# A change to a kernel

A Trainium2 kernel in Tile. Each change is traced through the code before it is run; then its result is given, and at the end why.

## The inputs

From the reference program:

~~~python
D_MODEL = 2048
BATCH = 1
SEQ = 512
DEPTH = 1
N_MIXERS = 2
GRID_W = 64
N_HEADS = 16
HEAD_DIM = D_MODEL // N_HEADS
WIN_H_MAX = 8
WIN_W = 16
CONV_WIDTH = 31
D_FF = 4 * D_MODEL
N_CONV_LAYERS = (DEPTH + N_MIXERS - 1) // N_MIXERS
N_NA_LAYERS = DEPTH // N_MIXERS
NORM_EPS = 1e-5
kernel_name = "hybrid_conformer_natten_encoder"
_drawn_inputs = setup_inputs
def setup_inputs(seed: int = 0) -> dict:
    key = jax.random.key(seed)
    ks = jax.random.split(key, 24)
    def nrm(k, shape, scale):
        return jax.random.normal(k, shape, jnp.float32) * scale
    d = D_MODEL
    return {
        "x": nrm(ks[0], (BATCH, SEQ, d), 1.0),
        "norm_mix_g": 1.0 + nrm(ks[1], (DEPTH, d), 0.02),
        "norm_ffn_g": 1.0 + nrm(ks[2], (DEPTH, d), 0.02),
        "final_norm_g": 1.0 + nrm(ks[3], (d,), 0.02),
        "conv_w_pw1": nrm(ks[4], (N_CONV_LAYERS, d, 2 * d), d ** -0.5),
        "conv_b_pw1": nrm(ks[5], (N_CONV_LAYERS, 2 * d), 0.02),
        "conv_w_dw": nrm(ks[6], (N_CONV_LAYERS, CONV_WIDTH, d), CONV_WIDTH ** -0.5),
        "conv_b_dw": nrm(ks[7], (N_CONV_LAYERS, d), 0.02),
        "conv_ln_g": 1.0 + nrm(ks[8], (N_CONV_LAYERS, d), 0.02),
        "conv_ln_b": nrm(ks[9], (N_CONV_LAYERS, d), 0.02),
        "conv_w_pw2": nrm(ks[10], (N_CONV_LAYERS, d, d), d ** -0.5),
        "conv_b_pw2": nrm(ks[11], (N_CONV_LAYERS, d), 0.02),
        "na_w_qkv": nrm(ks[12], (N_NA_LAYERS, d, 3 * d), d ** -0.5),
        "na_b_qkv": nrm(ks[13], (N_NA_LAYERS, 3 * d), 0.02),
        "na_rpb": nrm(ks[14], (N_NA_LAYERS, N_HEADS, 2 * WIN_H_MAX - 1, 2 * WIN_W - 1), 0.1),
        "na_w_o": nrm(ks[15], (N_NA_LAYERS, d, d), d ** -0.5),
        "na_b_o": nrm(ks[16], (N_NA_LAYERS, d), 0.02),
        "ffn_w_up": nrm(ks[17], (DEPTH, d, D_FF), d ** -0.5),
        "ffn_w_down": nrm(ks[18], (DEPTH, D_FF, d), D_FF ** -0.5),
    }
def setup_inputs(seed=0):
    import zlib
    import numpy as np
    out = dict(_drawn_inputs(seed))
    spreads = {}
    factors = {'norm_mix_g': 4.394,
     'norm_ffn_g': 3.32,
     'final_norm_g': 8.683,
     'conv_b_pw1': 4.394,
     'conv_ln_g': 4.199,
     'conv_ln_b': 4.88,
     'conv_b_pw2': 3.203,
     'conv_b_dw': 7.13}
    for name, (base, spread) in spreads.items():
        noise = np.random.default_rng([zlib.crc32(name.encode()), seed]).standard_normal(out[name].shape)
        drawn = base * np.exp(spread * noise) if base else spread * noise
        out[name] = __import__('jax').numpy.asarray(drawn.astype(out[name].dtype))
    for name, factor in factors.items():
        out[name] = (out[name] * factor).astype(out[name].dtype)
    return out
~~~

## The kernel

This version passes the check below.

~~~python
from contextlib import ExitStack
import concourse.bass as bass
import concourse.tile as tile
from concourse import mybir
from concourse.masks import make_identity
from concourse._compat import with_exitstack
F32 = mybir.dt.float32
F32R = mybir.dt.float32r
AF = mybir.ActivationFunctionType
ALU = mybir.AluOpType
PSUM = bass.MemoryType.PSUM
P = 128
T = 512
D = 2048
DFF = 8192
NK = D // P
CW = 31
HALF = CW // 2
UW = T + CW - 1
EPS = 1e-5
C_GMIX, C_GFFN, C_GFIN, C_BA, C_BG, C_BDW, C_LNG, C_LNB, C_BPW2 = (16 * i for i in range(9))
HT = T // 2
EDGE = HT + 16
WBUFS = 3
FORM_AT = {(0, 2): 6, (1, 0): 7}
FIRST_UNITS = [(u, p) for u in range(2) for p in range(3)] + [(0, 3), (1, 3)]
POOL_TAPS = [5, 5, 6, 5] * 3 + [6, 5, 9]
LAST_POOL, LAST_PE = (7, 9), (7, 8)
PE_TAPS = max(LAST_PE)
SHIFT_FROM = 2
WARM = 8
FIRST_POOL = 8
SUM_AT, SCALE_AT = (0, 15), (1, 13)
PE_AT = (2, 4)
SPLIT_AT = (1, 4)
NEXT_AT = 7
TAIL = (20, 7, 4, 2, 3)
LN_AT = ((0, 2, 2), (0, 3, 0), (0, 3, 1))
UNIT = 256
N_UNITS = DFF // UNIT
FIN_POOL = (4, 8), ()
@with_exitstack
def conformer_layer(ctx: ExitStack, tc: tile.TileContext, xT, vecs, wdw, w1, w2, wupb, wdn, outT):
    nc = tc.nc
    const = ctx.enter_context(tc.tile_pool(name="const", bufs=1))
    acts = ctx.enter_context(tc.tile_pool(name="acts", bufs=1))
    wpool = ctx.enter_context(tc.tile_pool(name="wpool", bufs=WBUFS))
    pp = ctx.enter_context(tc.tile_pool(name="pp", bufs=1, space=PSUM))
    ctx.enter_context(tc.manual_schedule(engines={mybir.EngineType.PE}))
    vec = const.tile([P, 144], F32, name="vec")
    ones = const.tile([P, P], F32, name="ones")
    nc.vector.memset(ones, 1.0)
    ident = const.tile([P, P], F32, name="ident")
    make_identity(nc, ident)
    tiny = const.tile([P, 1], F32, name="tiny")
    nc.scalar.activation(out=tiny, in_=ones[:, 0:1], func=AF.Sigmoid)
    invd = const.tile([P, 2], F32, name="invd")
    nc.vector.memset(invd[:, 0:1], 1.0 / D)
    nc.vector.memset(invd[:, 1:2], -1.0 / D)
    nmean = const.tile([P, P], F32, name="nmean")
    nc.vector.memset(nmean, -1.0 / P)
    mhalf = const.tile([P, 4], F32, name="mhalf")
    nc.vector.memset(mhalf, -0.5)
    slots = [acts.tile([P, 7, T], F32R, name=f"slot{i}") for i in range(5)]
    def hl(k):
        return tuple(slots[n // 7][:, n % 7, :] for n in (2 * k, 2 * k + 1))
    def col(base, k):
        return vec[:, base + k : base + k + 1]
    pieces = []
    w1v = w1.rearrange("(k p) (s c) -> p s k c", p=P, s=2)
    for k in range(0, NK, 2):
        pieces.append((w1v[:, :, k : k + 2, 0 : 2 * P], [P, 2, 2, 2 * P]))
    for j in range(2, NK):
        for k in range(0, NK, 4):
            pieces.append((w1v[:, :, k : k + 4, j * P : (j + 1) * P], [P, 2, 4, P]))
    n_p1 = len(pieces)
    def wide(w, r0, c0):
        pieces.append((w[r0 : r0 + 2 * P, c0 : c0 + 512].rearrange("(k p) c -> p k c", p=P), [P, 2, 512]))
    for g in range(4):
        for k in range(0, NK, 2):
            wide(w2, k * P, g * 512)
    BLOCKS = [P, 2, 4, P]
    piece_of = {}
    def up_piece(u, p):
        piece_of[u, p] = len(pieces)
        pieces.append((wupb[u, p], BLOCKS))
    def down_pieces(units):
        for g in range(4):
            for u in units:
                wide(wdn, u * UNIT, g * 512)
    jobs = [("up", FIRST_UNITS)]
    for u in range(2, N_UNITS):
        jobs.append(("up", [(u, p) for p in range(4)]))
        if u % 2 == 0 and 2 <= u < N_UNITS - 2:
            jobs.append(("down", (u - 2, u - 1)))
    jobs.append(("down", tuple(range(N_UNITS - 4, N_UNITS))))
    for kind, what in jobs:
        if kind == "up":
            for u, p in what:
                up_piece(u, p)
        else:
            down_pieces(what)
    raws, prepped = {}, {}
    state = {"raw": 0, "prep": 0}
    def fetch(upto):
        while state["raw"] < min(upto, len(pieces)):
            i = state["raw"]
            src, shape = pieces[i]
            r = wtile(i, "wr", F32)
            if i < n_p1:
                for s in range(2):
                    nc.sync.dma_start(out=r[:, s], in_=src[:, s])
            elif shape is BLOCKS:
                nc.sync.dma_start(out=r.rearrange("p a b c -> p (a b c)"), in_=src)
            else:
                nc.sync.dma_start(out=r, in_=src)
            raws[i] = r
            state["raw"] += 1
    def home(i, tag):
        if i == n_p1 and tag != "wr":
            return ph1, tag, 1
        if (i < n_p1 and i % 4 == 3) or i == n_p1 + 4:
            return ph1, tag + "4", 1
        return wpool, tag, WBUFS
    def wtile(i, tag, dtype, shape=None):
        pool, tag, bufs = home(i, tag)
        return pool.tile(shape or pieces[i][1], dtype, tag=tag, name=f"{tag}{i}", bufs=bufs)
    def split_hi(i):
        r = raws[i]
        if i == len(pieces) - 1:
            prepped[i] = slots[1][:, 0:2], slots[1][:, 2:4]
        else:
            prepped[i] = wtile(i, "wh", F32R), wtile(i, "wl", F32R)
        nc.scalar.copy(out=prepped[i][0], in_=r)
    def split_lo(i, eng):
        r = raws.pop(i)
        hi, lo = prepped[i]
        eng.tensor_tensor(out=lo, in0=r, in1=hi.bitcast(F32), op=ALU.subtract)
    def split_blocks(i):
        r = raws.pop(i)
        s = wpool.tile(BLOCKS, F32, tag="ws", name=f"ws{i}", bufs=2)
        hr, hs = (wpool.tile([P, 2, n, P], F32R, tag="wh", name=f"wh{i}_{n}", bufs=WBUFS) for n in (3, 4))
        lr, ls = (wpool.tile([P, 2, n, P], F32R, tag="wl", name=f"wl{i}_{n}", bufs=WBUFS) for n in (3, 4))
        prepped[i] = (hr, lr), (hs, ls)
        nc.scalar.copy(out=hr, in_=r[:, :, 1:4])
        nc.vector.tensor_tensor(
            out=s[:, :, 0:2], in0=r[:, :, 1:3], in1=r[:, :, 0:1].to_broadcast([P, 2, 2, P]), op=ALU.add
        )
        nc.vector.tensor_add(out=s[:, :, 2], in0=s[:, :, 0], in1=r[:, :, 2])
        nc.vector.tensor_add(out=s[:, :, 3], in0=s[:, :, 2], in1=r[:, :, 3])
        nc.vector.tensor_tensor(out=lr, in0=r[:, :, 1:4], in1=hr.bitcast(F32), op=ALU.subtract)
        nc.scalar.copy(out=hs, in_=s)
        nc.vector.tensor_tensor(out=ls, in0=s, in1=hs.bitcast(F32), op=ALU.subtract)
    def prep(upto):
        fetch(upto + 2)
        while state["prep"] < min(upto, len(pieces)):
            i = state["prep"]
            state["prep"] += 1
            if pieces[i][1] is BLOCKS:
                split_blocks(i)
                continue
            split_hi(i)
            split_lo(i, nc.gpsimd if FIRST_POOL <= i < n_p1 else nc.vector)
    def mm3(out, wh, wl, xh, xl, start, stop, **kw):
        nc.tensor.matmul(out, lhsT=wh, rhs=xh, start=start, stop=False, **kw)
        nc.tensor.matmul(out, lhsT=wh, rhs=xl, start=False, stop=False, **kw)
        nc.tensor.matmul(out, lhsT=wl, rhs=xh, start=False, stop=stop, **kw)
    banks_of = {"mm": 4, "x": 3, "y": 1}
    def bank(tag, name):
        return pp.tile([P, T], F32, tag=tag, name=name, bufs=banks_of[tag])
    def diag(r, name, pool):
        n = r.shape[1]
        tag, bufs = ("diag", 2) if pool is ph1 else ("z", 3)
        dg = pool.tile([P, 4, P], F32, tag=tag, name=f"dg_{name}", bufs=bufs)[:, 0:n]
        nc.vector.tensor_tensor(
            out=dg,
            in0=ident[:, None, :].to_broadcast([P, n, P]),
            in1=r[:, :, None].to_broadcast([P, n, P]),
            op=ALU.mult,
        )
        return dg
    def spread(dg, out, start=True):
        nc.tensor.matmul(
            out, lhsT=ones, rhs=dg.rearrange("p a b -> p (a b)"), start=start, stop=True, skip_group_check=True
        )
        return out
    def colsum(b, c0, parts, t0, n, first, last, neg=0):
        for i, part in enumerate(parts):
            for t in range(n):
                nc.tensor.matmul(
                    b[:, c0 + t : c0 + t + 1],
                    lhsT=part[:, t0 + t * P : t0 + (t + 1) * P],
                    rhs=invd[:, neg : neg + 1],
                    start=first and i == 0 and t == 0,
                    stop=last and i == len(parts) - 1,
                    skip_group_check=True,
                )
    def rms_scale(b, name, pool, n=4):
        ms = pool.tile([P, n], F32, tag=f"ms{n}", name=f"ms_{name}", bufs=2)
        nc.vector.tensor_scalar_add(out=ms, in0=b[:, 0:n], scalar1=EPS)
        r = pool.tile([P, n], F32, tag=f"rr{n}", name=f"rr_{name}", bufs=2)
        nc.gpsimd.tensor_tensor(out=r, in0=ms, in1=mhalf[:, 0:n], op=ALU.pow)
        return diag(r, name, pool)
    p1 = ExitStack()
    ph1 = p1.enter_context(tc.tile_pool(name="ph1", bufs=2, reuse_waits="tile"))
    warm = bank("y", "warm")
    for _ in range(WARM):
        nc.tensor.matmul(warm[:, 0:P], lhsT=ones, rhs=ones, start=True, stop=True)
    xg = [ph1.tile([P, 4, T], F32, tag=f"v{g}", name=f"x{g}", bufs=1) for g in range(4)]
    def load_x(k, n=1):
        nc.sync.dma_start(
            out=xg[k // 4][:, k % 4 : k % 4 + n, :],
            in_=xT[k * P : (k + n) * P].rearrange("(k p) t -> p k t", p=P),
        )
    nc.scalar.dma_start(out=vec, in_=vecs)
    for i in range(8):
        raws[i] = wtile(i, "wr", F32)
        prepped[i] = wtile(i, "wh", F32R), wtile(i, "wl", F32R)
        if i < 2:
            for kk in range(2):
                load_x(2 * i + kk)
                nc.sync.dma_start(out=raws[i][:, :, kk], in_=pieces[i][0][:, :, kk])
        else:
            for s in range(2):
                nc.sync.dma_start(out=raws[i][:, s], in_=pieces[i][0][:, s])
            load_x(2 * i, 2)
    state["raw"] = state["prep"] = 8
    wd = ph1.tile([P, NK, CW], F32, name="wd", bufs=1)
    nc.sync.dma_start(out=wd, in_=wdw)
    ubuf = [ph1.tile([P, UW], F32, tag=f"u{i}", name=f"u{i}", bufs=1) for i in range(3)]
    for u in ubuf:
        nc.gpsimd.memset(u[:, 0:HALF], 0.0)
        nc.gpsimd.memset(u[:, HALF + T : UW], 0.0)
    def x_of(k):
        return xg[k // 4][:, k % 4, :]
    def split_scaled(k, src, g):
        hi, lo = hl(k)
        nc.scalar.activation(out=hi, in_=src, func=AF.Copy, scale=g)
        nc.vector.scalar_tensor_tensor(
            out=lo, in0=src, scalar=g, in1=hi.bitcast(F32), op0=ALU.mult, op1=ALU.subtract
        )
        return hi, lo
    ah, al = [None] * NK, [None] * NK
    ssp = bank("x", "ssx")
    ss = ph1.tile([P, T], F32, tag="S", name="ss", bufs=1)
    sqx = {}
    def square_x(k):
        sqx[k] = ph1.tile([P, T], F32, tag=("sq", "vt")[len(sqx) % 2], name=f"sqx{k}")
        nc.scalar.activation(out=sqx[k], in_=x_of(k), func=AF.Square)
    def add_x(k):
        if k == 0:
            nc.vector.tensor_copy(out=ssp, in_=sqx[k])
        else:
            nc.vector.tensor_add(out=ss if k == NK - 1 else ssp, in0=sqx[k], in1=ssp)
    ordered = {mybir.EngineType.DVE, mybir.EngineType.Activation, mybir.EngineType.Pool}
    with tc.manual_schedule(engines=ordered):
        for k in range(NK):
            ah[k], al[k] = split_scaled(k, x_of(k), col(C_GMIX, k))
            i, kk = divmod(k, 2)
            if i < 2 or kk == 0:
                part = slice(kk, kk + 1 + (i > 1))
                r, (hi, lo) = raws[i][:, :, part], prepped[i]
                nc.scalar.copy(out=hi[:, :, part], in_=r)
                nc.vector.tensor_tensor(
                    out=lo[:, :, part], in0=r, in1=hi[:, :, part].bitcast(F32), op=ALU.subtract
                )
            square_x(k)
            if k:
                add_x(k - 1)
        add_x(NK - 1)
    for i in range(8):
        raws.pop(i)
    def pw1(j, t0=0, n=T, more=False, hooks=None):
        pa, pg = bank("mm", f"pa{j}_{t0}")[:, 0:n], bank("mm", f"pg{j}_{t0}")[:, 0:n]
        for k in range(0, NK, 4):
            i = 4 * j + k // 4
            prep(min(i + 4, n_p1))
            wh, wl = prepped[i] if more else prepped.pop(i)
            for kk in range(4):
                if hooks and k + kk in hooks:
                    hooks[k + kk]()
                xh, xl = ah[k + kk][:, t0 : t0 + n], al[k + kk][:, t0 : t0 + n]
                for s, b in ((0, pa), (1, pg)):
                    mm3(b, wh[:, s, kk], wl[:, s, kk], xh, xl, k + kk == 0, k + kk == NK - 1)
        return pa, pg
    def first_pairs(hooks):
        banks = [[bank("mm", f"p{a}{j}") for a in "ag"] for j in range(2)]
        steps = [(j, k) for k in range(12) for j in range(2)] + [(j, k) for j in range(2) for k in range(12, NK)]
        for j, k in steps:
            if k % 4 == 0 and k >= 4:
                prep(8 + k // 4 - (1 - j if k < 12 else 0))
            if (j, k) in hooks:
                hooks[j, k]()
            wh, wl = prepped[k // 2]
            c = slice(j * P, (j + 1) * P)
            for w, x, stop in ((wh, ah[k], False), (wh, al[k], False), (wl, ah[k], k == NK - 1)):
                for s in range(2):
                    nc.tensor.matmul(
                        banks[j][s], lhsT=w[:, s, k % 2, c], rhs=x, start=k == 0 and x is ah[k] and w is wh, stop=stop
                    )
        for i in range(8):
            prepped.pop(i)
        return banks
    vg = [None] * 4
    box = {}
    def glu(j, pa, pg, t0=0):
        n = pa.shape[1]
        r = box["rmix"][:, t0 : t0 + n]
        tg = ph1.tile([P, T], F32, tag="tg", name=f"tg{j}_{t0}", bufs=1)[:, 0:n]
        nc.vector.tensor_mul(out=tg, in0=pg, in1=r)
        nc.scalar.activation(out=tg, in_=tg, func=AF.Sigmoid, bias=col(C_BG, j))
        ta = ph1.tile([P, T], F32, tag="ta", name=f"ta{j}_{t0}", bufs=1)[:, 0:n]
        nc.vector.tensor_mul(out=ta, in0=pa, in1=r)
        nc.vector.scalar_tensor_tensor(
            out=ubuf[j % 3][:, HALF + t0 : HALF + t0 + n],
            in0=ta,
            scalar=col(C_BA, j),
            in1=tg,
            op0=ALU.add,
            op1=ALU.mult,
        )
    def conv_parts(j, npool, t0=0, n=T, npe=0):
        u = ubuf[j % 3][:, t0 : t0 + n + CW - 1]
        vt = ph1.tile([P, T], F32, tag="vt", name=f"vt{j}_{t0}")[:, 0:n]
        if t0 == 0:
            box["chain"] = [bank("x", f"acc{j}_{i}") for i in range(2)]
        chain = [b[:, t0 : t0 + n] for b in box["chain"]]
        end = CW - npe
        pc = []
        def on_pool(c):
            pm = ph1.tile([P, T], F32, tag="pm", name=f"pm{j}_{t0}_{c}", bufs=3)[:, 0:n]
            if c == 0:
                nc.scalar.activation(
                    out=pm, in_=u[:, 0:n], func=AF.Identity, scale=wd[:, j, 0:1], bias=col(C_BDW, j)
                )
                pc.append(pm)
                return
            nc.scalar.activation(out=pm, in_=u[:, c : c + n], func=AF.Copy, scale=wd[:, j, c : c + 1])
            pn = ph1.tile([P, T], F32, tag="pc", name=f"pc{j}_{t0}_{c}")[:, 0:n]
            nc.gpsimd.tensor_add(out=pn, in0=pc[-1], in1=pm)
            pc.append(pn)
        def on_vector(c):
            acc = chain[(c - npool) % 2]
            src = acc
            if c == npool and j >= SHIFT_FROM:
                src = box["kb"][:, t0 : t0 + n]
            elif c < npool + 2:
                w = wd[:, j, c : c + 1]
                if n == T:
                    nc.scalar.activation(out=acc, in_=u[:, c : c + n], func=AF.Copy, scale=w)
                else:
                    nc.vector.tensor_scalar_mul(out=acc, in0=u[:, c : c + n], scalar1=w)
                return
            nc.vector.scalar_tensor_tensor(
                out=acc if c < end - 1 else vt,
                in0=u[:, c : c + n],
                scalar=wd[:, j, c : c + 1],
                in1=src,
                op0=ALU.mult,
                op1=ALU.add,
            )
        def join():
            nc.vector.tensor_add(out=vt, in0=vt, in1=chain[(end - npool) % 2])
        return on_pool, on_vector, join, vt, pc
    def conv(j, npool):
        on_pool, on_vector, join, vt, pc = conv_parts(j, npool)
        for c in range(npool):
            on_pool(c)
        on_vector(npool + 1)
        for c in (npool, *range(npool + 2, CW)):
            on_vector(c)
        join()
        if j % 4 == 0:
            vg[j // 4] = ph1.tile([P, 4, T], F32, tag=f"v{j // 4}", name=f"v{j // 4}", bufs=1)
        nc.gpsimd.tensor_add(out=vg[j // 4][:, j % 4], in0=vt, in1=pc[-1])
    def conv_pe(acce, t0, n, i0, i1, npe):
        u = ubuf[(NK - 1) % 3]
        for i in range(i0, i1):
            c = CW - 1 - i
            nc.tensor.matmul(
                acce[:, t0 : t0 + n],
                lhsT=box["dgw"][:, i],
                rhs=u[:, t0 + c : t0 + c + n],
                start=i == 0,
                stop=i == npe - 1,
                skip_group_check=True,
            )
    def shift():
        box["kb"] = bank("y", "kb")
        nc.tensor.matmul(box["kb"], lhsT=nmean, rhs=vg[0][:, 0, :], start=True, stop=True)
    def sums(j):
        v = vg[j // 4][:, j % 4, :]
        if j < SHIFT_FROM:
            nc.vector.tensor_add(out=v, in0=v, in1=box["kb"])
        sq = ph1.tile([P, T], F32, tag="sq", name=f"sq{j}")
        nc.scalar.activation(out=sq, in_=v, func=AF.Square)
        box[j] = (v, sq)
        if j == NK - 2:
            return
        if j == 0:
            box["S"] = ph1.tile([P, T], F32, tag="S", name="S", bufs=1)
            box["Q"] = ph1.tile([P, T], F32, tag="Q", name="Q", bufs=1)
            nc.gpsimd.tensor_copy(out=box["S"], in_=v)
            nc.gpsimd.tensor_copy(out=box["Q"], in_=sq)
        else:
            nc.gpsimd.tensor_add(out=box["S"], in0=box["S"], in1=v)
            nc.gpsimd.tensor_add(out=box["Q"], in0=box["Q"], in1=sq)
    def x_sum():
        with tc.high_priority():
            b = bank("x", "cs_mix")
            colsum(b, 0, [ss], 0, 4, True, True)
            box["dg"] = rms_scale(b, "mix", ph1)
    def x_scale():
        with tc.high_priority():
            box["rmix"] = ph1.tile([P, T], F32, name="rmix", bufs=1)
            nc.scalar.copy(out=box["rmix"], in_=spread(box["dg"], bank("x", "sp_mix")))
    held = first_pairs({SUM_AT: x_sum, SCALE_AT: x_scale})
    for j in range(2):
        glu(j, *held[j])
    conv(0, POOL_TAPS[0])
    for j in range(2, NK - 1):
        banks = pw1(j)
        glu(j, *banks)
        if j == 3:
            shift()
            for i in range(2):
                sums(i)
        if j >= 2:
            conv(j - 1, POOL_TAPS[j - 1])
            if j >= 3:
                sums(j - 1)
        if j == NK - 3:
            box["dgw"] = ph1.tile([P, PE_TAPS, P], F32, tag="xn", name="dgw", bufs=1)
            for i in range(PE_TAPS):
                c = CW - 1 - i
                nc.scalar.activation(out=box["dgw"][:, i], in_=ident, func=AF.Copy, scale=wd[:, NK - 1, c : c + 1])
    last = NK - 1
    halves = (slice(0, HT), slice(HT, T))
    banks_a = pw1(last, 0, EDGE, more=True)
    fetch(n_p1 + 5)
    state["prep"] = n_p1 + 5
    split_hi(n_p1)
    split_lo(n_p1, nc.vector)
    glu(last, *banks_a)
    conv(last - 1, POOL_TAPS[last - 1])
    sums(last - 1)
    banks_b = pw1(last, HT, HT)
    S, Q = box["S"], box["Q"]
    sqlast = ph1.tile([P, T], F32, tag="sq", name="sqlast")
    vlast = vg[last // 4][:, last % 4]
    mus = ph1.tile([P, T], F32, name="mus", bufs=1)
    sh, sl = zip(*(hl(k) for k in range(NK)))
    st = [{}, {}]
    def ln_sums(h):
        t0 = HT * h
        colsum(cols, 4 * h, [S, box[last - 1][0]], t0, 2, h == 0, False, 1)
        colsum(cols, 4 * h + 2, [Q, box[last - 1][1]], t0, 2, False, False)
    def ln_last(h):
        t0 = HT * h
        colsum(cols, 4 * h, [vlast], t0, 2, False, True, 1)
        colsum(cols, 4 * h + 2, [sqlast], t0, 2, False, True)
    def ln_square(h):
        nc.scalar.activation(out=sqlast[:, halves[h]], in_=vlast[:, halves[h]], func=AF.Square)
    def ln_diag_mean(h):
        st[h]["dm"] = diag(cols[:, 4 * h : 4 * h + 2], f"mu{h}", ph1)
    def ln_mean(h):
        b = rstd[:, 0:HT]
        spread(st[h]["dm"], b, h == 1)
        nc.scalar.copy(out=mus[:, halves[h]], in_=b)
    def ln_m2(h):
        st[h]["m2"] = ph1.tile([P, 2], F32, name=f"m2{h}", bufs=1)
        nc.scalar.activation(out=st[h]["m2"], in_=cols[:, 4 * h : 4 * h + 2], func=AF.Square)
    def ln_var(h):
        st[h]["var"] = ph1.tile([P, 2], F32, name=f"var{h}", bufs=1)
        nc.vector.tensor_sub(out=st[h]["var"], in0=cols[:, 4 * h + 2 : 4 * h + 4], in1=st[h]["m2"])
    def ln_guard(h):
        v = st[h]["var"]
        nc.vector.tensor_scalar(out=v, in0=v, scalar1=0.0, scalar2=EPS, op0=ALU.max, op1=ALU.add)
    def ln_power(h):
        st[h]["r"] = ph1.tile([P, 2], F32, name=f"lnr{h}", bufs=1)
        nc.gpsimd.tensor_tensor(out=st[h]["r"], in0=st[h]["var"], in1=mhalf[:, 0:2], op=ALU.pow)
    def ln_diag_scale(h):
        st[h]["dr"] = diag(st[h]["r"], f"lnr{h}", ph1)
    def ln_scale(h):
        spread(st[h]["dr"], scale_of[h], h == 1)
    tmp = {}
    def ln_a(k, h):
        t = ph1.tile([P, T], F32, tag=("pc", "tg")[k % 2], name=f"lt{k}_{h}", bufs=2 - k % 2)[:, 0:HT]
        nc.gpsimd.tensor_add(out=t, in0=vg[k // 4][:, k % 4, halves[h]], in1=mus[:, halves[h]])
        tmp["t", k, h] = t
    def ln_b(k, h):
        t = ph1.tile([P, T], F32, tag=("vt", "ta")[k % 2], name=f"lu{k}_{h}", bufs=2 - k % 2)[:, 0:HT]
        nc.vector.tensor_mul(out=t, in0=tmp["t", k, h], in1=scale_of[h])
        s = ph1.tile([P, HT], F32, tag="ls", name=f"ls{k}_{h}")
        nc.scalar.activation(out=s, in_=t, func=AF.Silu, scale=col(C_LNG, k), bias=col(C_LNB, k))
        nc.scalar.copy(out=sh[k][:, halves[h]], in_=s)
        tmp["s", k, h] = s
    def ln_c(k, h):
        nc.vector.tensor_sub(
            out=sl[k][:, halves[h]], in0=tmp["s", k, h], in1=sh[k][:, halves[h]].bitcast(F32)
        )
    def ln(k):
        t = ph1.tile([P, T], F32, tag="pc", name=f"lt{k}")
        nc.gpsimd.tensor_add(out=t, in0=vg[k // 4][:, k % 4], in1=mus)
        t2 = ph1.tile([P, T], F32, tag="vt", name=f"lu{k}")
        for h in range(2):
            nc.vector.tensor_mul(out=t2[:, halves[h]], in0=t[:, halves[h]], in1=scale_of[h])
        s = ph1.tile([P, T], F32, tag="pm", name=f"ls{k}", bufs=3)
        nc.scalar.activation(out=s, in_=t2, func=AF.Silu, scale=col(C_LNG, k), bias=col(C_LNB, k))
        nc.scalar.copy(out=sh[k], in_=s)
        nc.vector.tensor_sub(out=sl[k], in0=s, in1=sh[k].bitcast(F32))
    with tc.manual_schedule(engines=ordered):
        acc0, rstd = bank("mm", "acce0"), bank("x", "acce1")
        npool, npe = LAST_POOL[0], LAST_PE[0]
        on_pool, on_vector, join, vt, pc = conv_parts(last, npool, 0, HT, npe)
        npool1, npe1 = LAST_POOL[1], LAST_PE[1]
        on_pool1, on_vector1, join1, vt1, pc1 = conv_parts(last, npool1, HT, HT, npe1)
        taps = list(range(npool1, CW - npe1))
        def some(n):
            for _ in range(n):
                if taps:
                    on_vector1(taps.pop(0))
        for c in range(npool):
            on_pool(c)
            if c in SPLIT_AT:
                split_hi(n_p1 + 1 + SPLIT_AT.index(c))
        for c in range(npool, TAIL[0]):
            on_vector(c)
        conv_pe(acc0, 0, HT, 0, npe, npe)
        glu(last, *(b[:, EDGE - HT : HT] for b in banks_b), EDGE)
        some(1)
        cols = bank("y", "cols")
        scale_of = cols[:, HT:T], rstd[:, HT:T]
        ln_sums(0)
        conv_pe(rstd, HT, HT, 0, PE_AT[0], npe1)
        for c in range(TAIL[0], CW - npe - 2):
            on_vector(c)
        v = vlast[:, halves[0]]
        nc.vector.tensor_add(out=v, in0=pc[-1], in1=acc0[:, halves[0]])
        for c in range(CW - npe - 2, CW - npe):
            on_vector(c)
        join()
        nc.vector.tensor_add(out=v, in0=v, in1=vt)
        for c in range(5):
            on_pool1(c)
            if c == 2:
                split_hi(n_p1 + 3)
        ln_square(0)
        for c in range(5, TAIL[1]):
            on_pool1(c)
        some(TAIL[2])
        ln_last(0)
        conv_pe(rstd, HT, HT, PE_AT[0], PE_AT[1], npe1)
        ln_m2(0)
        ln_diag_mean(0)
        ln_var(0)
        ln_guard(0)
        ln_power(0)
        some(3)
        ln_mean(0)
        nc.scalar.activation(out=tiny, in_=ones[:, 0:1], func=AF.Silu)
        ln_diag_scale(0)
        ln_scale(0)
        conv_pe(rstd, HT, HT, PE_AT[1], npe1, npe1)
        ln_a(0, 0)
        ln_a(1, 0)
        for c in range(TAIL[1], npool1):
            on_pool1(c)
        some(TAIL[3])
        for k in range(0, 8, 2):
            if k < 6:
                ln_a(k + 2, 0)
                ln_a(k + 3, 0)
            ln_b(k, 0)
            ln_b(k + 1, 0)
            if k == 0:
                ln_sums(1)
            if k == 2:
                v = vlast[:, halves[1]]
                nc.vector.tensor_add(out=v, in0=pc1[-1], in1=rstd[:, halves[1]])
                some(99)
                ln_c(k, 0)
                join1()
                nc.vector.tensor_add(out=v, in0=v, in1=vt1)
                ln_square(1)
                ln_c(k + 1, 0)
            else:
                some(TAIL[4])
                ln_c(k, 0)
                ln_c(k + 1, 0)
            if k < 4:
                split_lo(n_p1 + 1 + k // 2, nc.vector)
        split_lo(n_p1 + 3, nc.gpsimd)
    def second_sums():
        ln_last(1)
        with tc.manual_schedule(engines=ordered):
            ln_m2(1)
            ln_diag_mean(1)
            ln_var(1)
            ln_guard(1)
            ln_power(1)
            ln_diag_scale(1)
    def second_mean():
        ln_mean(1)
    def second_scale():
        ln_scale(1)
        with tc.manual_schedule(engines=ordered):
            ln_a(0, 1)
            for k in range(8):
                if k < 7:
                    ln_a(k + 1, 1)
                ln_b(k, 1)
                if k:
                    ln_c(k - 1, 1)
                if k == NEXT_AT:
                    split_hi(n_p1 + 4)
                    split_lo(n_p1 + 4, nc.gpsimd)
            ln_c(7, 1)
        for k in range(8, NK):
            ln(k)
        p1.close()
    ng = {"n": 0}
    pi = {"i": n_p1}
    def group(nk, rows_hi, rows_lo, hooks=None, split=0):
        n = ng["n"]
        ng["n"] += 1
        banks = box["banks"] = [bank("mm" if n % 2 == 0 else "xxxy"[m], f"g{n}_{m}") for m in range(4)]
        i0 = pi["i"]
        pi["i"] += nk // 2
        spans = [(h * HT, HT, p) for h in range(2) for p in range(split)]
        spans += [(0, T, p) for p in range(split, nk // 2)]
        for t0, w, p in spans:
            prep(i0 + p + 3 if t0 or w == T else min(i0 + p + 3, i0 + split))
            wh, wl = prepped[i0 + p]
            tok = slice(t0, t0 + w)
            order = [(kk, m) for kk in range(2) for m in range(4)]
            if w < T:
                order = [(kk, m) for m in range(4) for kk in range(2)]
            for kk, m in order:
                if hooks and kk == 0 and (t0, p, m) in hooks:
                    hooks[t0, p, m]()
                k = 2 * p + kk
                c = slice(m * P, (m + 1) * P)
                mm3(
                    banks[m][:, tok],
                    wh[:, kk, c],
                    wl[:, kk, c],
                    rows_hi[k][:, tok],
                    rows_lo[k][:, tok],
                    k == 0 and t0 == 0,
                    k == nk - 1,
                    skip_group_check=split > 0,
                )
        return banks
    OF_RAW = ((3, 3, 0), (6, 0, 0), (4, 1, 0))
    OF_SUM = ((0, 3, 1), (2, 2, 1), (1, 1, 1), (5, 2, 0))
    T4_OF, blocks_of = [], {}
    def pair_operand(kt):
        if kt < 3:
            return ph2.tile([P, 7, 2, HT], F32R, tag=f"T{kt}", name=f"T{kt}", bufs=1)
        return slots[kt - 3].rearrange("p a (h t) -> p a h t", h=2)
    def form(kt, b):
        t1, t2, t3, t4, b11, b12, b21, b22 = (b[:, i] for i in range(8))
        nc.vector.tensor_sub(out=t3, in0=b12, in1=b22)
        nc.vector.tensor_sub(out=t1, in0=b22, in1=b21)
        nc.vector.scalar_tensor_tensor(out=t2, in0=t3, scalar=-1.0, in1=b21, op0=ALU.mult, op1=ALU.subtract)
        nc.vector.tensor_add(out=t4, in0=t2, in1=b11)
    def place(kt, b):
        o = pair_operand(kt)
        nc.scalar.copy(out=o[:, :, 0], in_=b[:, 0:7])
        nc.vector.tensor_tensor(out=o[:, :, 1], in0=b[:, 0:7], in1=o[:, :, 0].bitcast(F32), op=ALU.subtract)
        assert len(T4_OF) == kt
        T4_OF.append(o)
    hT = []
    Q2 = None
    for g in range(4):
        hooks = {}
        if g == 0:
            hooks = dict(zip(LN_AT, (second_sums, second_mean, second_scale)))
        if g == 3:
            hooks = {(0, 2 + 2 * i, 0): (lambda kt: lambda: place(kt, blocks_of[kt]))(3 + i) for i in range(3)}
        banks = group(NK, sh, sl, hooks, split=4 if g == 0 else 0)
        if g == 0:
            ph2 = ctx.enter_context(tc.tile_pool(name="ph2", bufs=2, reuse_waits="tile"))
            for i in range(4):
                t = ph2.tile([P, 4, T], F32, tag=f"h{i}", name=f"h{i}", bufs=1)
                nc.sync.dma_start(out=t, in_=xT[i * 4 * P : (i + 1) * 4 * P].rearrange("(k p) t -> p k t", p=P))
                hT.append(t)
            Q2 = ph2.tile([P, T], F32, tag="Q2", name="Q2", bufs=1)
        for m in range(4):
            k = 4 * g + m
            h = hT[g][:, m, :]
            nc.vector.scalar_tensor_tensor(
                out=h, in0=banks[m], scalar=col(C_BPW2, k), in1=h, op0=ALU.add, op1=ALU.add
            )
            if m % 2 == 0:
                blocks = ph2.tile([P, 8, HT], F32, tag="z", name=f"blocks{k // 2}", bufs=3)
            at = 4 + m % 2 * 2
            nc.scalar.activation(
                out=blocks[:, at : at + 2].rearrange("p a b -> p (a b)"), in_=h, func=AF.Copy, scale=col(C_GFFN, k)
            )
            sq = ph2.tile([P, T], F32, tag="W", name=f"sqh{k}", bufs=1)
            nc.scalar.activation(out=sq, in_=h, func=AF.Square)
            if k == 0:
                nc.gpsimd.tensor_copy(out=Q2, in_=sq)
            else:
                nc.gpsimd.tensor_add(out=Q2, in0=Q2, in1=sq)
            if m % 2:
                blocks_of[k // 2] = blocks
                if g < 3:
                    form(k // 2, blocks)
                if k // 2 < 3:
                    place(k // 2, blocks)
    def ffn_sum(b):
        colsum(b, 0, [Q2], 0, 4, False, True)
        box["dg"] = rms_scale(b, "ffn", ph2)
    def ffn_scale():
        r2 = box["r2"] = ph2.tile([P, T], F32, tag="Q2", name="r2", bufs=1)
        nc.scalar.copy(out=r2, in_=spread(box["dg"], bank("mm", "sp_ffn")))
    z_of = {}
    unit_banks = {}
    def up(parts):
        for u, p in parts:
            if u not in unit_banks:
                n = ng["n"]
                ng["n"] += 1
                unit_banks[u] = [bank("mm" if n % 2 == 0 else "xxxy"[m], f"u{u}_{m}") for m in range(4)]
            banks = unit_banks[u]
            i = pi["i"]
            pi["i"] += 1
            assert i == piece_of[u, p]
            prep(i + 2)
            if len(T4_OF) < 8 and (u, p) in FORM_AT:
                kt = FORM_AT[u, p]
                form(kt, blocks_of[kt])
                place(kt, blocks_of[kt])
            if (u, p) == FIRST_UNITS[-2]:
                ffn_sum(unit_banks[1][0][:, HT:T])
            for (wh, wl), of in zip(prepped.pop(i), (OF_RAW, OF_SUM)):
                for kk in range(2):
                    kt = 2 * p + kk
                    for b, (x, q, half) in enumerate(of):
                        out = banks[q][:, half * HT : half * HT + HT]
                        xh, xl = T4_OF[kt][:, x, 0], T4_OF[kt][:, x, 1]
                        first = kt == 0 and (of is OF_RAW or (q, half) == (2, 1))
                        mm3(out, wh[:, kk, b], wl[:, kk, b], xh, xl, first, kt == 7, skip_group_check=True)
                if (u, p) == FIRST_UNITS[-1] and of is OF_RAW:
                    ffn_scale()
                    activate(0, box["c0"])
            if p == 3:
                c = combine(u, unit_banks.pop(u))
                if u:
                    activate(u, c)
                else:
                    box["c0"] = c
    def combine(u, banks):
        def two(b):
            return b.rearrange("p (a t) -> p a t", a=2)
        c = ph2.tile([P, 6, HT], F32, tag="W", name=f"c{u}", bufs=1)
        q1 = c[:, 0]
        def bc(a):
            return a[:, None, :].to_broadcast([P, 2, HT])
        nc.scalar.copy(out=q1, in_=banks[0][:, 0:HT])
        nc.vector.tensor_tensor(out=c[:, 2:6:2], in0=two(banks[1]), in1=bc(q1), op=ALU.add)
        nc.vector.tensor_tensor(out=c[:, 3:6:2], in0=two(banks[2]), in1=bc(c[:, 4]), op=ALU.add)
        nc.vector.tensor_tensor(out=c[:, 0:2], in0=two(banks[3]), in1=bc(c[:, 5]), op=ALU.subtract)
        nc.vector.tensor_sub(out=c[:, 3], in0=c[:, 3], in1=banks[3][:, HT:T])
        return c
    def activate(u, c):
        t = c[:, 0:4].rearrange("p (m a) t -> p m (a t)", m=2)
        nc.vector.scalar_tensor_tensor(
            out=t, in0=t, scalar=0.0, in1=box["r2"][:, None, :].to_broadcast([P, 2, T]), op0=ALU.max, op1=ALU.mult
        )
        nc.scalar.activation(out=t, in_=t, func=AF.Square)
        if u == N_UNITS - 1:
            zh, zl = slots[0][:, 0:2], slots[0][:, 2:4]
        else:
            z = ph2.tile([P, 2, 2, T], F32R, tag="z", name=f"z{u}", bufs=3)
            zh, zl = z[:, 0], z[:, 1]
        nc.scalar.copy(out=zh, in_=t)
        nc.vector.tensor_sub(out=zl, in0=t, in1=zh.bitcast(F32))
        z_of[u] = [(zh[:, m], zl[:, m]) for m in range(2)]
    Q3 = None
    for kind, what in jobs[:-1]:
        if kind == "up":
            up(what)
            continue
        zh, zl = zip(*(t for u in what for t in z_of[u]))
        for g in range(4):
            banks = group(2 * len(what), zh, zl)
            for m in range(4):
                h = hT[g][:, m, :]
                nc.vector.tensor_add(out=h, in0=h, in1=banks[m])
    last_units = jobs[-1][1]
    zh, zl = zip(*(t for u in last_units for t in z_of[u]))
    kc = len(zh)
    Q3 = ph2.tile([P, T], F32, tag="Q2", name="Q3", bufs=1)
    sqo = [ph2.tile([P, 7, T], F32, tag=f"T{i}", name=f"sqo{i}", bufs=1) for i in range(3)]
    def sq_of(k):
        return sqo[k // 7][:, k % 7, :]
    for g in range(3):
        banks = group(kc, zh, zl)
        for m in range(4):
            k = 4 * g + m
            h = hT[g][:, m, :]
            nc.vector.tensor_add(out=h, in0=h, in1=banks[m])
            sq = sq_of(k)
            nc.scalar.activation(out=sq, in_=h, func=AF.Square)
            nc.scalar.activation(out=h, in_=h, func=AF.Copy, scale=col(C_GFIN, k))
            if k == 0:
                nc.vector.tensor_copy(out=Q3, in_=sq)
            else:
                nc.vector.tensor_add(out=Q3, in0=Q3, in1=sq)
    sqs = [sq_of(12 + m) for m in range(4)]
    def finish(t0):
        tok = slice(t0, t0 + HT)
        with tc.manual_schedule(engines=ordered):
            for m in range(4):
                h = hT[3][:, m, tok]
                nc.vector.tensor_add(out=h, in0=h, in1=box["banks"][m][:, tok])
                nc.scalar.activation(out=sqs[m][:, tok], in_=h, func=AF.Square)
                if t0 == 0 and m:
                    nc.vector.tensor_add(out=Q3[:, tok], in0=Q3[:, tok], in1=sqs[m - 1][:, tok])
            if t0 == 0:
                nc.vector.tensor_add(out=Q3[:, tok], in0=Q3[:, tok], in1=sqs[3][:, tok])
            for m in range(4):
                h = hT[3][:, m, tok]
                nc.scalar.activation(out=h, in_=h, func=AF.Copy, scale=col(C_GFIN, 12 + m))
    def fin_sum(t0=0):
        if t0 == 0:
            b = bank("mm", "cs_fin0")
            colsum(b, 0, [Q3], t0, 2, True, True)
        else:
            b = box["csb"]
            colsum(b, 0, sqs, t0, 2, False, True)
        with tc.manual_schedule(engines=ordered):
            box["dg"] = rms_scale(b, f"fin{t0}", ph2, 2)
    def fin_head():
        box["csb"] = bank("mm", "cs_finb")
        colsum(box["csb"], 0, [Q3], HT, 2, True, False)
    def fin_scale(t0=0):
        tok = slice(t0, t0 + HT)
        rf = spread(box["dg"], bank("mm", f"sp_fin{t0}")[:, 0:HT])
        rfs = ph2.tile([P, T], F32, tag="W", name=f"rfs{t0}", bufs=1)[:, 0:HT]
        with tc.manual_schedule(engines=ordered):
            if FIN_POOL[t0 > 0]:
                nc.scalar.copy(out=rfs, in_=rf)
            for i, (g, m, n) in enumerate(fin_parts):
                h2 = hT[g][:, m : m + n, tok]
                if i in FIN_POOL[t0 > 0]:
                    nc.gpsimd.tensor_mul(out=h2, in0=h2, in1=rfs[:, None, :].to_broadcast([P, n, HT]))
                else:
                    nc.vector.tensor_mul(out=h2, in0=h2, in1=rf[:, None, :].to_broadcast([P, n, HT]))
        for g, m, n in fin_parts:
            k = 4 * g + m
            nc.sync.dma_start(
                out=outT[k * P : (k + n) * P, tok].rearrange("(k p) t -> p k t", p=P),
                in_=hT[g][:, m : m + n, tok],
            )
    fin_parts = [(0, 0, 1), (0, 1, 1)] + [(i // 2, i % 2 * 2, 2) for i in range(1, 8)]
    group(
        kc,
        zh,
        zl,
        {(HT, 0, 0): lambda: finish(0), (HT, 0, 3): fin_sum, (HT, 1, 2): fin_scale, (HT, 3, 0): fin_head},
        split=kc // 2,
    )
    finish(HT)
    fin_sum(HT)
    fin_scale(HT)
def kernel(**inputs):
    import numpy as np
    import concourse.bacc as bacc
    from concourse.bass_utils import run_bass_kernel_spmd
    a = {k: np.asarray(v) for k, v in inputs.items()}
    def cols(v):
        return v.reshape(-1, P).T
    def blocks(w):
        w = w.reshape(4, 2, 2, P, N_UNITS, 2, P)
        w = np.stack([w[:, :, 1, :, :, 0], w[:, :, 0, :, :, 0], w[:, :, 1, :, :, 1], w[:, :, 0, :, :, 1]], axis=4)
        return np.ascontiguousarray(w.transpose(3, 0, 2, 1, 4, 5)).reshape(N_UNITS, 4, P, 8 * P)
    arrays = {
        "xT": np.ascontiguousarray(a["x"][0].T),
        "vecs": np.ascontiguousarray(
            np.concatenate(
                [
                    cols(a["norm_mix_g"][0]),
                    cols(a["norm_ffn_g"][0]),
                    cols(a["final_norm_g"]),
                    cols(a["conv_b_pw1"][0]),
                    cols(a["conv_b_dw"][0]),
                    cols(a["conv_ln_g"][0]),
                    cols(a["conv_ln_b"][0]),
                    cols(a["conv_b_pw2"][0]),
                ],
                axis=1,
            )
        ),
        "wdw": np.ascontiguousarray(a["conv_w_dw"][0].reshape(CW, NK, P).transpose(2, 1, 0)),
        "w1": np.ascontiguousarray(a["conv_w_pw1"][0]),
        "w2": np.ascontiguousarray(a["conv_w_pw2"][0]),
        "wupb": blocks(a["ffn_w_up"][0]),
        "wdn": np.ascontiguousarray(a["ffn_w_down"][0]),
    }
    nc = bacc.Bacc("TRN2", target_bir_lowering=False, num_devices=1, dynamic_dma_scratch_size=1024)
    args = [
        nc.dram_tensor(n, v.shape, mybir.dt.from_np(v.dtype), kind="ExternalInput").ap() for n, v in arrays.items()
    ]
    out = nc.dram_tensor("outT", (D, T), F32, kind="ExternalOutput").ap()
    with tile.TileContext(nc, schedule_with_timeline_sim=True) as tc:
        conformer_layer(tc, *args, out)
    r = run_bass_kernel_spmd(nc, [arrays], core_ids=[0])
    return np.ascontiguousarray(r.results[0]["outT"].T)[None]
~~~

## The check

Each version is built for the chip and then run in the instruction-level simulator with its race detector on. The run must end, and the outputs must be finite and agree with the reference within bounds. A version can fail by a data race, a semaphore race, a deadlock, NaN or inf, wrong values, a read of memory that it has not written, or a refusal by the build. The simulator fills memory that was never written with NaN and refuses most reads of bytes that still belong to an earlier tile. Tile gives a tile its slot at its first write; tiles of one tag take their slots in the order in which the code first writes them, while other ready work may be reordered; a deadlock over slots is found when the kernel is built. The race detector takes semaphore waits and drains, with what follows from them, as order. Queue order serves between TensorE's matmuls and transposes, except in the row-tile case below; on another engine it does not order a compute instruction's write after an earlier compute instruction's read, whatever the distance. It also counts as data races, when nothing orders them, two engines on one PSUM bank and 32-partition quadrant, reads included; two matmuls from different row tiles of one tiling mode into one bank and quadrant; and two Pool instructions in which different Q7 cores both read or both write the same 16 partitions, the cores being counted from each operand's start partition. A wait on an engine's compute instruction covers its earlier compute instructions. Most reads of SBUF or PSUM bytes last written under another tensor's name are refused, padding included.

## Change 1, to the kernel above

~~~diff
--- before.py
+++ after.py
@@ -25,17 +25,17 @@
 FORM_AT = {(0, 2): 6, (1, 0): 7}
 FIRST_UNITS = [(u, p) for u in range(2) for p in range(3)] + [(0, 3), (1, 3)]
 POOL_TAPS = [5, 5, 6, 5] * 3 + [6, 5, 9]
-LAST_POOL, LAST_PE = (7, 9), (7, 8)
+LAST_POOL, LAST_PE = (7, 7), (7, 12)
 PE_TAPS = max(LAST_PE)
 SHIFT_FROM = 2
 WARM = 8
 FIRST_POOL = 8
 SUM_AT, SCALE_AT = (0, 15), (1, 13)
-PE_AT = (2, 4)
+PE_AT = 5
 SPLIT_AT = (1, 4)
 NEXT_AT = 7
-TAIL = (20, 7, 4, 2, 3)
-LN_AT = ((0, 2, 2), (0, 3, 0), (0, 3, 1))
+LN_AT = ((0, 1, 0), (0, 2, 0), (0, 3, 0))
+LN_FIRST = (3, 6)
 UNIT = 256
 N_UNITS = DFF // UNIT
 FIN_POOL = (4, 8), ()
@@ -309,11 +309,10 @@
         tg = ph1.tile([P, T], F32, tag="tg", name=f"tg{j}_{t0}", bufs=1)[:, 0:n]
         nc.vector.tensor_mul(out=tg, in0=pg, in1=r)
         nc.scalar.activation(out=tg, in_=tg, func=AF.Sigmoid, bias=col(C_BG, j))
-        ta = ph1.tile([P, T], F32, tag="ta", name=f"ta{j}_{t0}", bufs=1)[:, 0:n]
-        nc.vector.tensor_mul(out=ta, in0=pa, in1=r)
+        nc.vector.tensor_mul(out=pa, in0=pa, in1=r)
         nc.vector.scalar_tensor_tensor(
             out=ubuf[j % 3][:, HALF + t0 : HALF + t0 + n],
-            in0=ta,
+            in0=pa,
             scalar=col(C_BA, j),
             in1=tg,
             op0=ALU.add,
@@ -343,7 +342,7 @@
             acc = chain[(c - npool) % 2]
             src = acc
             if c == npool and j >= SHIFT_FROM:
-                src = box["kb"][:, t0 : t0 + n]
+                src = box["kbs"] if t0 else box["kb"][:, 0:n]
             elif c < npool + 2:
                 w = wd[:, j, c : c + 1]
                 if n == T:
@@ -373,7 +372,7 @@
         if j % 4 == 0:
             vg[j // 4] = ph1.tile([P, 4, T], F32, tag=f"v{j // 4}", name=f"v{j // 4}", bufs=1)
         nc.gpsimd.tensor_add(out=vg[j // 4][:, j % 4], in0=vt, in1=pc[-1])
-    def conv_pe(acce, t0, n, i0, i1, npe):
+    def conv_pe(acce, t0, n, i0, i1, npe, start=True):
         u = ubuf[(NK - 1) % 3]
         for i in range(i0, i1):
             c = CW - 1 - i
@@ -381,13 +380,15 @@
                 acce[:, t0 : t0 + n],
                 lhsT=box["dgw"][:, i],
                 rhs=u[:, t0 + c : t0 + c + n],
-                start=i == 0,
+                start=start and i == 0,
                 stop=i == npe - 1,
                 skip_group_check=True,
             )
     def shift():
         box["kb"] = bank("y", "kb")
         nc.tensor.matmul(box["kb"], lhsT=nmean, rhs=vg[0][:, 0, :], start=True, stop=True)
+        box["kbs"] = ph1.tile([P, HT], F32, name="kbs", bufs=1)
+        nc.scalar.copy(out=box["kbs"], in_=box["kb"][:, HT:T])
     def sums(j):
         v = vg[j // 4][:, j % 4, :]
         if j < SHIFT_FROM:
@@ -465,7 +466,7 @@
         st[h]["dm"] = diag(cols[:, 4 * h : 4 * h + 2], f"mu{h}", ph1)
     def ln_mean(h):
         b = rstd[:, 0:HT]
-        spread(st[h]["dm"], b, h == 1)
+        spread(st[h]["dm"], b)
         nc.scalar.copy(out=mus[:, halves[h]], in_=b)
     def ln_m2(h):
         st[h]["m2"] = ph1.tile([P, 2], F32, name=f"m2{h}", bufs=1)
@@ -485,12 +486,12 @@
         spread(st[h]["dr"], scale_of[h], h == 1)
     tmp = {}
     def ln_a(k, h):
-        t = ph1.tile([P, T], F32, tag=("pc", "tg")[k % 2], name=f"lt{k}_{h}", bufs=2 - k % 2)[:, 0:HT]
+        t = ph1.tile([P, HT], F32, tag="lt", name=f"lt{k}_{h}", bufs=4)
         nc.gpsimd.tensor_add(out=t, in0=vg[k // 4][:, k % 4, halves[h]], in1=mus[:, halves[h]])
         tmp["t", k, h] = t
     def ln_b(k, h):
-        t = ph1.tile([P, T], F32, tag=("vt", "ta")[k % 2], name=f"lu{k}_{h}", bufs=2 - k % 2)[:, 0:HT]
-        nc.vector.tensor_mul(out=t, in0=tmp["t", k, h], in1=scale_of[h])
+        t = tmp["t", k, h]
+        nc.vector.tensor_mul(out=t, in0=t, in1=scale_of[h])
         s = ph1.tile([P, HT], F32, tag="ls", name=f"ls{k}_{h}")
         nc.scalar.activation(out=s, in_=t, func=AF.Silu, scale=col(C_LNG, k), bias=col(C_LNB, k))
         nc.scalar.copy(out=sh[k][:, halves[h]], in_=s)
@@ -509,100 +510,98 @@
         nc.scalar.activation(out=s, in_=t2, func=AF.Silu, scale=col(C_LNG, k), bias=col(C_LNB, k))
         nc.scalar.copy(out=sh[k], in_=s)
         nc.vector.tensor_sub(out=sl[k], in0=s, in1=sh[k].bitcast(F32))
+    def ln_step(k, h, n=8):
+        if k + 2 < n:
+            ln_a(k + 2, h)
+        ln_b(k, h)
+    def second_steps(k0, k1):
+        for k in range(k0, k1):
+            some_pool(1 + (k < 3))
+            ln_step(k, 0)
+            some(1 + (k < 3))
+            ln_c(k - 1, 0)
+            if k == 2:
+                split_lo(n_p1 + 2, nc.vector)
+            if k == 3:
+                split_hi(n_p1 + 3)
     with tc.manual_schedule(engines=ordered):
-        acc0, rstd = bank("mm", "acce0"), bank("x", "acce1")
+        acc0 = bank("mm", "acce0")
         npool, npe = LAST_POOL[0], LAST_PE[0]
         on_pool, on_vector, join, vt, pc = conv_parts(last, npool, 0, HT, npe)
-        npool1, npe1 = LAST_POOL[1], LAST_PE[1]
-        on_pool1, on_vector1, join1, vt1, pc1 = conv_parts(last, npool1, HT, HT, npe1)
-        taps = list(range(npool1, CW - npe1))
-        def some(n):
-            for _ in range(n):
-                if taps:
-                    on_vector1(taps.pop(0))
         for c in range(npool):
             on_pool(c)
             if c in SPLIT_AT:
                 split_hi(n_p1 + 1 + SPLIT_AT.index(c))
-        for c in range(npool, TAIL[0]):
-            on_vector(c)
         conv_pe(acc0, 0, HT, 0, npe, npe)
-        glu(last, *(b[:, EDGE - HT : HT] for b in banks_b), EDGE)
-        some(1)
-        cols = bank("y", "cols")
+        cols, rstd = bank("y", "cols"), bank("x", "acce1")
         scale_of = cols[:, HT:T], rstd[:, HT:T]
         ln_sums(0)
-        conv_pe(rstd, HT, HT, 0, PE_AT[0], npe1)
-        for c in range(TAIL[0], CW - npe - 2):
+        for c in range(npool, CW - npe):
             on_vector(c)
+        join()
         v = vlast[:, halves[0]]
         nc.vector.tensor_add(out=v, in0=pc[-1], in1=acc0[:, halves[0]])
-        for c in range(CW - npe - 2, CW - npe):
-            on_vector(c)
-        join()
         nc.vector.tensor_add(out=v, in0=v, in1=vt)
-        for c in range(5):
-            on_pool1(c)
-            if c == 2:
-                split_hi(n_p1 + 3)
         ln_square(0)
-        for c in range(5, TAIL[1]):
-            on_pool1(c)
-        some(TAIL[2])
         ln_last(0)
-        conv_pe(rstd, HT, HT, PE_AT[0], PE_AT[1], npe1)
+        glu(last, *(b[:, EDGE - HT : HT] for b in banks_b), EDGE)
+        npool1, npe1 = LAST_POOL[1], LAST_PE[1]
+        on_pool1, on_vector1, join1, vt1, pc1 = conv_parts(last, npool1, HT, HT, npe1)
+        taps, pool_taps = list(range(npool1, CW - npe1)), list(range(npool1))
+        def some(n, on=on_vector1, of=taps):
+            for _ in range(n):
+                if of:
+                    on(of.pop(0))
+        def some_pool(n):
+            some(n, on_pool1, pool_taps)
         ln_m2(0)
         ln_diag_mean(0)
         ln_var(0)
         ln_guard(0)
         ln_power(0)
-        some(3)
+        nc.scalar.activation(out=tiny, in_=ones[:, 0:1], func=AF.Silu)
         ln_mean(0)
-        nc.scalar.activation(out=tiny, in_=ones[:, 0:1], func=AF.Silu)
+        some(2)
         ln_diag_scale(0)
         ln_scale(0)
-        conv_pe(rstd, HT, HT, PE_AT[1], npe1, npe1)
+        conv_pe(rstd, HT, HT, 0, PE_AT, npe1, False)
         ln_a(0, 0)
         ln_a(1, 0)
-        for c in range(TAIL[1], npool1):
-            on_pool1(c)
-        some(TAIL[3])
-        for k in range(0, 8, 2):
-            if k < 6:
-                ln_a(k + 2, 0)
-                ln_a(k + 3, 0)
-            ln_b(k, 0)
-            ln_b(k + 1, 0)
-            if k == 0:
-                ln_sums(1)
-            if k == 2:
-                v = vlast[:, halves[1]]
-                nc.vector.tensor_add(out=v, in0=pc1[-1], in1=rstd[:, halves[1]])
-                some(99)
-                ln_c(k, 0)
-                join1()
-                nc.vector.tensor_add(out=v, in0=v, in1=vt1)
-                ln_square(1)
-                ln_c(k + 1, 0)
-            else:
-                some(TAIL[4])
-                ln_c(k, 0)
-                ln_c(k + 1, 0)
-            if k < 4:
-                split_lo(n_p1 + 1 + k // 2, nc.vector)
-        split_lo(n_p1 + 3, nc.gpsimd)
+        some_pool(2)
+        some(1)
+        ln_step(0, 0)
+        some(1)
+        split_lo(n_p1 + 1, nc.vector)
+        second_steps(1, LN_FIRST[0])
+    def second_taps():
+        conv_pe(rstd, HT, HT, PE_AT, npe1, npe1, False)
+        ln_sums(1)
+        with tc.manual_schedule(engines=ordered):
+            second_steps(*LN_FIRST)
+            some_pool(99)
+            some(99)
+            ln_c(LN_FIRST[1] - 1, 0)
+            join1()
+            v = vlast[:, halves[1]]
+            nc.vector.tensor_add(out=v, in0=pc1[-1], in1=rstd[:, halves[1]])
+            nc.vector.tensor_add(out=v, in0=v, in1=vt1)
+            ln_square(1)
     def second_sums():
         ln_last(1)
         with tc.manual_schedule(engines=ordered):
+            ln_step(LN_FIRST[1], 0)
+            split_lo(n_p1 + 3, nc.vector)
             ln_m2(1)
             ln_diag_mean(1)
             ln_var(1)
             ln_guard(1)
             ln_power(1)
+            ln_c(LN_FIRST[1], 0)
+            ln_step(LN_FIRST[1] + 1, 0)
             ln_diag_scale(1)
-    def second_mean():
+            ln_c(LN_FIRST[1] + 1, 0)
+    def second_scale():
         ln_mean(1)
-    def second_scale():
         ln_scale(1)
         with tc.manual_schedule(engines=ordered):
             ln_a(0, 1)
@@ -676,7 +675,7 @@
     for g in range(4):
         hooks = {}
         if g == 0:
-            hooks = dict(zip(LN_AT, (second_sums, second_mean, second_scale)))
+            hooks = dict(zip(LN_AT, (second_taps, second_sums, second_scale)))
         if g == 3:
             hooks = {(0, 2 + 2 * i, 0): (lambda kt: lambda: place(kt, blocks_of[kt]))(3 + i) for i in range(3)}
         banks = group(NK, sh, sl, hooks, split=4 if g == 0 else 0)
~~~

### Trace

1. Hunks in order.
- Constants: `LAST_POOL` (7, 7), `LAST_PE` (7, 12), so `PE_TAPS` is 12; `PE_AT` 5; new `LN_AT`, `LN_FIRST`; `TAIL` removed.
- `glu`: tag "ta" removed; VectorE scales `pa` in PSUM in place.
- `on_vector`: for `t0` nonzero the seed is SBUF `kbs`.
- `conv_pe`: new `start` argument.
- `shift`: new tile `kbs` [P, 256], a ScalarE copy of `kb[:, HT:T]`.
- `ln_mean`: `spread` always with start.
- `ln_a`, `ln_b`: tag "lt", 4 slots, product in place.
- Tail block reordered; new `ln_step`, `second_steps`, `second_taps`; `cols` and `rstd` allocated together; second `conv_parts` later.
- Hooks are now `second_taps`, `second_sums`, `second_scale`.

2. SBUF space in `ph1`, per partition. "ta" goes: -2048 B. `kbs`: +1024. "lt": 4 × 1024 = +4096. `dgw` goes from 8 × 512 to 12 × 512: +2048. Net growth is +5120 B. Does phase 1 fit?
- `slots`: 5 × 14336 = 71680.
- `wpool`: wr, wh, wl at 3 × 4096 each, plus ws at 2 × 4096 = 45056.
- `const`: about 2300.
- `ph1` before: v0 to v3 32768; wh, wl 8192; wr4, wh4, wl4 12288; wd 1984; u 3 × 2176 = 6528; S, Q, rmix, mus, tg, ta 12288; sq, vt, pc 12288; pm 6144; diag 4096; xn 4096; ls 2048; small about 500. Sum about 103200.
- Total before is about 222250, after about 227400.
The Trainium skill, "SBUF — State Buffer", gives 224 KiB active, 229376 B. With `dynamic_dma_scratch_size=1024` about 228350 B remain. The margin is about 900 B, and the padding of small tiles is only roughly counted here. It fits narrowly on this count.

3. `glu`. `tensor_mul(out=pa, in0=pa, in1=r)` has one PSUM input and an fp32 PSUM write, legal on VectorE. The next op reads `pa` (PSUM) and `tg` (SBUF). For the last call `pa` is `banks_b[:, 16:256]`, written by `pw1(last, HT, HT)`. Nothing else reads the unscaled `pa`.

4. `kbs`. It is written once in `shift` (j = 3) and read only with `t0 = HT`. The ScalarE read of `kb` and the VectorE reads in `sums` share a bank within one tensor, which Tile serialises. Last reader of `kb`: `on_vector(7)` for half 0. `cols` takes the single "y" slot at its first write in `ln_sums(0)` on PE. That write waits for `on_vector(7)`, which needs `ubuf` from `glu(last, *banks_a)` only. No cycle arises.

5. Tap coverage. Half 0: pool 0..6, vector 7..23, PE `c = 30 - i` for i 0..6 gives 24..30; columns up to 30 + 256 = 286 lie below `HALF + EDGE` = 287. Half 1: pool 0..6, vector 7..18, PE i 0..4 then 5..11 gives 30..19. `taps` has 12 entries: pops 2 + 1 + 1, k = 1, 2 take 4, k = 3, 4, 5 take 3, and `some(99)` takes 18, which writes `vt1` (`end - 1` = 18). `join1` adds `chain[12 % 2]` = chain 0, last written by tap 17 (10 % 2 = 0). Tap 18 reads chain 1. All 31 taps are counted once.

6. Accumulation bits on `rstd`. `ln_mean(0)` now comes first, with start: it clears the bank's bits and writes columns 0:256. `conv_pe(rstd, HT, HT, 0, 5, 12, False)` finds clear bits at 256:512, overwrites at i = 0 and then adds. The Trainium skill, "PSUM — Partial Sum Buffer", states this overwrite where bits are clear. No start matmul hits `rstd` before `second_taps` finishes taps 5..11. `ln_mean(1)` clears after `v` has read the sum; `ln_scale(1)` starts afresh. On `cols`: `ln_sums(0)` starts, `ln_scale(0)` and `ln_sums(1)` write clear columns without start. Values hold.

7. Tag "x", 3 slots. Does the second chain get its slots? Tile order: acc14_0, acc14_1, acc15_0, acc15_1 (half 0), `rstd`, then a question: `conv_parts(last, npool1, HT, ...)` has `if t0 == 0:` false, so it reuses `box["chain"]` at columns 256:512. Three live tiles: two chains and `rstd`. `rstd` is first written after half 0's chains, when acc14 tiles are released. This closes.

8. Tag "mm", 4 slots. `banks_a` 2, `banks_b` 2, `acc0` reuses a slot freed by `glu(banks_a)`. Group 0 needs four banks, freed by `glu(banks_b)` and the read of `acc0`, all in the tail block ahead of the hooks.

9. Tag "vt", 2 slots: `vt` half 0 is released at the add into `v`; `vt1` is written at tap 18 and read in `second_taps`. Tag "pc", 2 slots: half 0's `pc[-1]` is read before `some_pool(2)`. `pool_taps`: 2, then 2 + 2, then tap 6 at k = 3. But `pc[0]` is a "pm" tile, read by the add of tap 1 directly. `pc1[-1]` is held to `second_taps`, and `ln_a` no longer uses "pc". No conflict. Tag "lt": at most three live in `ln_step`. Tag "ls", 2 slots: `ln_c(k - 1)` follows `ln_b(k)`; slot of s(k) needs `ln_c(k - 2)`, earlier on VectorE. In `second_sums`: `ln_c(5)` ran in `second_taps`, `ln_c(6)` before `ln_step(7)`. No slot cycle.

10. Operands of group 0, order of tracing. With `split=4`, spans run (t0 = 0, p = 0..3) first, each using k = 2p, 2p + 1, in the order m outer, kk inner.
- p = 0 reads `sh/sl` 0, 1, half 0. `second_steps(1, 3)` ran `ln_b` 1, 2 and `ln_c` 0, 1. Present.
- Hook (0, 1, 0) `second_taps` fires before p = 1: `ln_b` 3..5, `ln_c` 2..4, then `ln_c(5)`. k = 2, 3 present.
- Hook (0, 2, 0): `ln_step(6)`, `ln_c(6)`, `ln_step(7)`, `ln_c(7)`; `ln_a(6)`, `ln_a(7)` came from steps 4, 5. k = 4..7 present.
- Hook (0, 3, 0) writes half 1 and k = 8..15, then `p1.close()`.

11. Weight splits. Piece n_p1 is split before the tail. `split_hi` +1, +2 at c = 1, 4; `split_lo(+1)` in the tail; `split_lo(+2)` at k = 2. `split_hi(+3)` at k = 3 inside `second_taps`; `split_lo(+3)` in `second_sums`. Span p = 3 does `prepped[i0 + 3]` before its hook, and the entry exists since `second_taps`. Pieces +1..+3 take the three wpool wh/wl slots, free after `banks_b`. `prep` arguments stay at most i0 + 4 below `state["prep"]` = n_p1 + 5. Piece +4 is split in `second_scale`, before span (HT, 0) preps +5.

12. Cycles across the ordered queues. PE order: span 0, taps 5..11, `ln_sums(1)`, span 1, `ln_last(1)`, span 2, `ln_mean(1)`. Span 1 needs `sl` 2, 3, issued on VectorE before the read of `rstd`. `ln_sums(1)` writes `cols` while `ln_b` reads `cols[:, HT:T]`; Tile orders the bank by trace, and each wait points to an earlier-traced instruction. Tag "diag": dm0, dr0, dm1, dr1; dr1 reuses dr0's slot, freed at `ln_scale(0)`. The raw piece +4 sits in "wr4"; piece +3's raw slot is free before the tail. Piece n_p1's `wh` in `ph1` is read by span (HT, 0) after `p1.close()`, and `ph2` opens only after the group is traced, with Tile's release depending on all readers.

13. Weighing. No certain fault appears. The tightest item is SBUF space in step 2, with under 1 KiB of margin on a rough count, which would be a build refusal. The riskiest new access is `conv_pe(rstd, ..., False)`, closed by `spread(st[h]["dm"], b)` clearing the bank just before it. The forecast is a pass.

Verdict before the run: it passes the check (chance of passing: 62 in 100).

### Result

The version passed the check. It also gave the right result on a Trainium2 chip.

## Why change 1 passed

A near version deadlocked:

~~~text
DeadlockException: Deadlock detected!
Tile wr69_3474 (needed by I-3475, InstDMACopy from kernel.py::116) is waiting for a slot of tag 'wr' of pool 'wpool' (bufs=3); all of that tag's slots are held by wr65_3003, wr66_3105, wr67_3107.
Tile cols_3328 (needed by I-3330, InstMatmult from kernel.py::190) is waiting for a slot of tag 'y' of pool 'pp' (bufs=1); all of that tag's slots are held by kb_883.
If the tiles on a line above must be live at the same time, raise bufs= for their tag or give some of them another tag.
  line 907, in kernel: with tile.TileContext(nc, schedule_with_timeline_sim=True) as tc:
~~~

From that version to this one:

~~~diff
--- before.py
+++ after.py
@@ -343,5 +343,5 @@
             src = acc
             if c == npool and j >= SHIFT_FROM:
-                src = box["kb"][:, t0 : t0 + n]
+                src = box["kbs"] if t0 else box["kb"][:, 0:n]
             elif c < npool + 2:
                 w = wd[:, j, c : c + 1]
@@ -388,4 +388,6 @@
         box["kb"] = bank("y", "kb")
         nc.tensor.matmul(box["kb"], lhsT=nmean, rhs=vg[0][:, 0, :], start=True, stop=True)
+        box["kbs"] = ph1.tile([P, HT], F32, name="kbs", bufs=1)
+        nc.scalar.copy(out=box["kbs"], in_=box["kb"][:, HT:T])
     def sums(j):
         v = vg[j // 4][:, j % 4, :]
~~~

The weakest point is tag "y", which has one slot (`banks_of`), held by `kb` and then by `cols`. The rule is in the message: `cols_3328` waits for the slot held by `kb_883`, so every read of `kb` must be able to finish before the first matmul into `cols`.

The change traces `ln_sums(0)` early, on the manually ordered PE queue. In the near version the first half-1 vector tap, in `some(2)`, still reads `box["kb"][:, t0 : t0 + n]`. On the ordered VectorE queue that tap stands behind `ln_diag_mean(0)`, which reads `cols`. So `cols` waits for `kb`, and `kb` waits for `cols`. The `wr69_3474` line is likely a consequence of the stalled queues. No program was built.

`src = box["kbs"] if t0 else box["kb"][:, 0:n]`, with the ScalarE copy in `shift`, breaks the cycle. The last read of `kb` becomes `on_vector(7)` of half 0, and nothing ahead of it needs `cols`. In the original kernel, `some(1)` read `kb` before `cols = bank("y", "cols")` and `ln_sums(0)`, which protected it.

The trace in hindsight. The forecast was right. Step 4 decided it: `kb` is last read by half 0's `on_vector(7)`.

False steps:
- Step 4, "needs `ubuf` ... only": it also reads `kb` and `wd`, and needs an "x" slot freed by `conv(last - 2)`.
- Step 8, "all in the tail block": one group-0 bank takes a `banks_a` slot, freed by `glu(last, *banks_a)` before the tail.
- Step 11, "at most i0 + 4": span (0, 256, 3) gives min(i0 + 6, i0 + 4), but the spans from (HT, 2) on, the full-width ones included, pass i0 + 5 or more; span (HT, 0) passes i0 + 3, not "preps +5". Piece +5 is prepped at span (HT, 3).

Step 2 rested on guessed padding and usable size, step 12 on release after `p1.close()`; the build and run settle both.

To carry over. When a reordering moves the first write of a tile in a one-slot tag earlier, find the last read of the tile that holds that slot. Check that this read does not stand, on a manually ordered queue, behind an instruction that needs the new tile.
